# A change to a kernel

A Trainium2 kernel in raw Bass. Each change is traced through the code before it is run; then its result is given, and at the end why.

## The inputs

From the reference program:

~~~python
D_MODEL = 1024
BATCH = 1
SEQ = 512
DEPTH = 2
GRID_W = 64
CTX_LEN = 256
N_EVEN = (DEPTH + 1) // 2
N_ODD = DEPTH // 2
RNN_WIDTH = D_MODEL // 2
LRU_HEADS = 8
LRU_HEAD_DIM = RNN_WIDTH // LRU_HEADS
LRU_CONV = 4
LRU_C = 8.0
LRU_A_MIN = 0.9
LRU_A_MAX = 0.999
HYENA_WIDTH = D_MODEL // 2
HYENA_ORDER = 2
HYENA_SHORT_CONV = 3
FILTER_EMB = 33
FILTER_HIDDEN = 64
HYENA_DECAY_TARGET = 1e-2
HYENA_FAST_PCT = 0.3
HYENA_SLOW_PCT = 1.5
HYENA_SHIFT = 0.05
IN_WIDTH = 2 * RNN_WIDTH + (HYENA_ORDER + 1) * HYENA_WIDTH
CONF_KERNEL = 31
N_EXPERTS = 16
EC_CAPACITY = 2
EXPERT_FF = 1024
N_MOD = 6
EPS = 1e-6
DEPTH_2 = 1
N_MIXERS = 4
MIX_WIDTH = 256
HEAD_DIM = 64
N_HEADS = 4
NORM_EPS = 1e-6
NEG_INF = -1e30
GDN_CONV = 4
GDN_CHUNK = 64
SG_CHUNK = 128
SG_GROUPS = 4
SG_GROUP_DIM = MIX_WIDTH // SG_GROUPS
RWKV_DECAY_RANK = 64
RWKV_A_RANK = 64
RWKV_GN_EPS = 64e-5
RW_WIDTH = 3 * MIX_WIDTH + RWKV_DECAY_RANK + RWKV_A_RANK
NSA_KV_DIM = HEAD_DIM
NSA_CMP_LEN = 32
NSA_SEL_BLOCK = 64
def setup_inputs(seed=0):
    out = dict(first_inputs(seed))
    for name, value in second_inputs(seed + 1).items():
        if name != "x":
            out[name + "_2"] = value
    return out
def setup_inputs(seed=0):
    import zlib
    import numpy as np
    out = dict(_drawn_inputs(seed))
    spreads = {}
    factors = {'conv_a_b': 2.772,
     'lru_br': 51.932,
     'lru_bi': 27.395,
     'conv_b_b': 6.671,
     'filt_freq': 2.904,
     'cf_b1': 8.0,
     'cf_dw_b': 7.293,
     'cf_ln_b': 8.0,
     'cf_b2': 8.0,
     'sg_ln_gain_2': 4.685,
     'sg_ln_bias_2': 32.819,
     'sg_b_s_2': 3.004,
     'rw_w_up_2': 3.293,
     'rw_a0_2': 5.545,
     'rw_k_k_2': 136.26,
     'rw_k_a_2': 3.283,
     'rw_gn_bias_2': 8.0,
     'nsa_cmp_pos_2': 4.99,
     'gdn_norm_2': 2.736,
     'rw_gn_gain_2': 2.978}
    for name, (base, spread) in spreads.items():
        noise = np.random.default_rng([zlib.crc32(name.encode()), seed]).standard_normal(out[name].shape)
        drawn = base * np.exp(spread * noise) if base else spread * noise
        out[name] = jnp.asarray(drawn.astype(out[name].dtype))
    for name, factor in factors.items():
        out[name] = (out[name] * factor).astype(out[name].dtype)
    return out
~~~

## The kernel

This version passes the check below. Parts that the changes do not touch are left out, as marked.

~~~python
import itertools
import math
import numpy as np
import concourse.bass as bass
from concourse import mybir
F32 = mybir.dt.float32
ALU = mybir.AluOpType
ACT = mybir.ActivationFunctionType
AXX = mybir.AxisListType.X
P = 128
T = 512
D = 1024
KD = D // P
# ... lines 14 to 40 left out
VEC = [("norm1_g", 16), ("norm2_g", 16), ("b_mod", 96), ("conv_a_w", 16), ("conv_a_b", 4),
# ... lines 42 to 46 left out
       ("final_gain_2", 8), ("c", 8), ("c_ctx", 8),
# ... lines 48 to 54 left out
CONST = [("ident", 128), ("ones", 128), ("sign", 128), ("signs", 1), ("blk1", 128), ("i64", 64), ("strict", 64), ("incl", 64),
# ... lines 56 to 64 left out
def shape_constants():
# ... lines 66 to 71 left out
    put("ones", np.ones((P, P)))
# ... lines 73 to 136 left out
class Kernel:
    def __init__(self, nc, a, known):
# ... lines 139 to 143 left out
        self.X = sb("residual", [P, KD, T])
        self.H = sb("normed", [P, KD, T])
# ... lines 146 to 152 left out
        self.RS = [self.R, self.SQ[:, 0, :]]
# ... lines 154 to 157 left out
        self.bank = [nc.alloc_psum_tensor(f"bank{i}", [P, 512], F32) for i in range(8)]
# ... lines 159 to 164 left out
    def up(self, sem, name=None, step=1):
        s = self.sem(sem)
        self.count[sem] += step
        if name is not None:
            assert name not in self.counted, name
            self.counted[name] = (sem, self.count[sem])
        return s, step
    def at(self, name):
        sem, value = self.known[name] if self.known else ("vector", 1)
        return self.sem(sem), value
# ... lines 175 to 177 left out
    def act(self, ins, name=None):
        ins.then_inc(*self.up("scalar", name))
        self.nc.scalar.wait_ge(self.sems["scalar"], self.count["scalar"])
    def pool(self, ins, name):
        ins.then_inc(*self.up("pool", name))
    def mm(self, out, lhsT, rhs, start=True, stop=True):
        return self.nc.tensor.matmul(out, lhsT, rhs, start=start, stop=stop, skip_group_check=True)
# ... lines 185 to 191 left out
    def vector_of(self, name, i=0, n=1, parts=P):
        o = VOFF[name] + i
        return self.V[0:parts, o:o + n]
    def con(self, name, i=0, n=None, p0=0, p1=P):
        o = COFF[name] + i
        return self.C[p0:p1, o:o + (n if n is not None else dict(CONST)[name] - i)]
# ... lines 198 to 232 left out
def strips_tensor(k, name, c, kd, src, b):
    t = k.nc.tensor
    t.wait_ge(*k.at(f"{name}.sq{c}"))
    for g in range(4):
        ins = k.mm(k.bank[b][32 * g:32 * g + 32, 0:P], k.con("ones", 0, 32), src[:, g * P:(g + 1) * P], c == 0, c == kd - 1)
    ins.then_inc(*k.up("tensor", f"{name}.sum{c}"))
def square_scalar(k, name, c, dst, src, ready, scale=1.0):
    k.nc.scalar.wait_ge(*k.at(ready))
    k.act(k.nc.scalar.activation(dst, src, ACT.Square, scale=scale), f"{name}.sq{c}")
def root_table_scalar(k):
    k.act(k.nc.scalar.activation(k.SM[:, 63:64], k.con("ones", 0, 1), ACT.Sqrt))
# ... lines 244 to 250 left out
def apart_vector(k, name, i=0, rows=None, strip="strip"):
    rows = k.RT[:, i, :] if rows is None else rows
    k.vec(k.nc.vector.tensor_tensor(fm3(k.RS[i][:, :], 4), rows.unsqueeze(1).broadcast_to([P, 4, P]),
# ... lines 254 to 258 left out
def spread_tensor(k, name, b, i=0):
    t = k.nc.tensor
    t.wait_ge(*k.at(f"{name}.strips"))
    k.mm(k.bank[b][:, :], k.con("ones"), k.RS[i][:, :]).then_inc(*k.up("tensor", f"{name}.spread"))
def modulated_vector(k, name, norm, b, src, slot, dst):
    v = k.nc.vector
    v.wait_ge(*k.at(f"{norm}.spread"))
# ... lines 266 to 268 left out
def rms_tensor(k, name, kd, n, b=7):
    for c in range(kd):
        k.nc.tensor.wait_ge(*k.at(f"{name}.sq{c}"))
        k.mm(k.bank[b][:, 0:n], k.con("ones"), k.SQ[:, c % 2, 0:n], c == 0, c == kd - 1).then_inc(
# ... lines 273 to 277 left out
def modulate_scalar(k, name, shift, dst):
    for c in range(KD):
        k.nc.scalar.wait_ge(*k.at(f"{name}.scaled{c}"))
        k.act(k.nc.scalar.activation(dst(c), dst(c), ACT.Identity, bias=shift(c)), f"{name}.shifted{c}")
def gain_vector(k, slot, norm, off, layer, scale_chunk, r=0):
    v = k.nc.vector
    k.vec(v.tensor_scalar(k.GA[:, slot, :], k.MOD[:, layer, scale_chunk:scale_chunk + 8, r], 1.0, None, ALU.add))
    k.vec(v.tensor_tensor(k.GA[:, slot, :], k.GA[:, slot, :], k.vector_of(norm, off, 8), ALU.mult))
# ... lines 286 to 365 left out
def pair_scalar(k, f, name, i):
    k.nc.scalar.wait_ge(*k.at(f"{name}.a{i}"))
    k.act(k.nc.scalar.copy(f.u[:, 1 + i % 2, :], k.bank[f.banks[i % 2][0]][:, LOW]), f"{name}.p{i}")
# ... lines 369 to 383 left out
def pair_vector(k, f, name, i, gate, last, between=None):
    v = k.nc.vector
    a, b = (k.bank[n] for n in f.banks[i % 2])
    x0, x1, u = k.X[:, 2 * i, :], k.X[:, 2 * i + 1, :], f.u[:, 0, :]
# ... lines 388 to 416 left out
def dwconv_vector(k, dst, src, n, wname, w0, stride, ntap, lead, bname=None, b0=0, name=None):
    v, last = k.nc.vector, [j for j in range(ntap) if j != lead][-1]
    bias = None if bname is None else k.vector_of(bname, b0)
    if bias is None:
        k.vec(v.tensor_scalar(dst[:, 0:n], src[:, 0:n], k.vector_of(wname, w0 + lead * stride), None, ALU.mult))
    else:
        k.vec(v.tensor_scalar(dst[:, 0:n], src[:, 0:n], k.vector_of(wname, w0 + lead * stride), bias, ALU.mult, ALU.add))
    for j in range(ntap):
        d = j - lead
        if d:
            lo, hi = max(0, -d), min(n, n - d)
            k.vec(v.scalar_tensor_tensor(out=dst[:, lo:hi], in0=src[:, lo + d:hi + d], scalar=k.vector_of(wname, w0 + j * stride),
# ... lines 429 to 447 left out
def softplus_scalar(k, name, x, tmp):
# ... lines 449 to 451 left out
    k.act(s.activation(tmp, tmp, ACT.Exp, scale=-1.0), f"{name}.exp")
# ... lines 453 to 501 left out
def mods_vector(k, g):
# ... lines 503 to 505 left out
    bias = k.vector_of("b_mod", 48 * layer + 16 * i, 16).rearrange("p (q j) -> p q j", q=4)
# ... lines 507 to 516 left out
        self.both = at.sb("filt_both", [P, RW])
# ... lines 518 to 526 left out
class Mixer:
    def __init__(self, k):
        at = Place(k.nc, k.base)
# ... lines 530 to 551 left out
        self.wm = k.X[:, :, :].rearrange("p (s c) t -> p s (c t)", s=2)
# ... lines 553 to 561 left out
def data_loads(k, m):
# ... lines 563 to 565 left out
    s.dma_start(k.X[:, :, :], a["x_fm"].rearrange("p (k t) -> p k t", k=KD)).then_inc(*k.up("x_in", "x.in", 16))
# ... lines 567 to 612 left out
def constants_tensor(k, b, count):
    for _ in range(count):
        k.mm(k.bank[b][:, 0:NFIRST - 1], k.con("ones"), k.C[:, 0:NFIRST - 1])
def taps_tensor(k, f, o):
    t, bank = k.nc.tensor, k.bank
# ... lines 618 to 633 left out
def bins_tensor(k, f, o):
    t, bank = k.nc.tensor, k.bank
    t.wait_ge(*k.at(f"sp.parts{o}.1"))
    for j in range(9):
# ... lines 638 to 646 left out
        else:
            for n in range(2):
                k.mm(b[0:1, :], k.con("signs"), f.parts[:, 0, n, :], n == 0, False)
            ins = k.mm(b[0:1, :], k.con("ones", 0, 1, 0, 1), f.edge[:, :], False, True)
        ins.then_inc(*k.up("tensor", f"sp.bins{o}.{j}"))
        yield
def sine_vector(k, ps, layer, dst, name):
    v, f = k.nc.vector, k.vector_of(f"filt_freq{layer}", parts=FHID)
    k.vec(v.tensor_scalar(dst, ps, k.vector_of(f"filt_b{layer + 1}", parts=FHID), f, ALU.add, ALU.mult))
# ... lines 656 to 662 left out
def opening_vector(k, m, f):
    v, bank, SPL = k.nc.vector, k.bank, k.SPL
# ... lines 665 to 668 left out
    k.vec(v.memset(f.hid[FHID:FHID + 1, 1, :], 1.0), "sp.ones")
    v.wait_ge(*k.at("vecs"))
    k.vec(v.tensor_scalar(SPL[:, 0, :], k.vector_of("lru_lam", 0, 8), -1.0, None, ALU.mult), "rate.in")
# ... lines 672 to 697 left out
    for c in range(KD):
        scaled_vector(k, "mc", c, m.xc[:, c, :], 1, m.rc[:, :], m.xc[:, c, :])
        scaled_vector(k, "mx", c, k.X[:, c, :], 0, k.R[:, :], k.H[:, c, :])
# ... lines 701 to 713 left out
    v, bank, q, parts = k.nc.vector, k.bank, f.q, f.parts
# ... lines 715 to 734 left out
def opening_scalar(k, m, f):
# ... lines 736 to 739 left out
    k.act(s.activation(k.cs[:, :, 0], k.vector_of("c", 0, 8), ACT.Silu))
    k.act(s.activation(k.cs[:, :, 1], k.vector_of("c_ctx", 0, 8), ACT.Silu), "cond")
    k.act(s.activation(k.SM[:, 62:63], k.vector_of("c", 0, 1), ACT.Sin, scale=0.0))
# ... lines 743 to 754 left out
    squares_scalar(k, "rx", lambda c: k.X[:, c, :], range(3), T)
    root_scalar(k, "rc", TC, m.rc)
    squares_scalar(k, "rx", lambda c: k.X[:, c, :], range(3, KD), T)
    root_scalar(k, "rx", T, k.R)
    for j in range(KD + 4):
        if j < 9:
            kept_scalar(k, m, 0, j)
        if j >= 4:
            c = j - 4
            s.wait_ge(*k.at(f"mc.scaled{c}"))
            k.act(s.activation(m.xc[:, c, :], m.xc[:, c, :], ACT.Identity, bias=k.MOD[:, 0, c, 1:2]), f"mc.shifted{c}")
            s.wait_ge(*k.at(f"mx.scaled{c}"))
            k.act(s.activation(k.H[:, c, :], k.H[:, c, :], ACT.Identity, bias=k.MOD[:, 0, c, 0:1]), f"mx.shifted{c}")
# ... lines 768 to 776 left out
def kept_scalar(k, m, o, j):
    s, ps = k.nc.scalar, k.bank[j % 4]
    s.wait_ge(*k.at(f"sp.bins{o}.{j}"))
    if j == 0:
        k.act(s.copy(m.kf[:, o, 8, :], ps[:, :]))
    parts = P if j < 8 else 1
    k.act(s.copy(m.kf[0:parts, o, j, :], ps[0:parts, :]), f"sp.kept{o}.{j}")
# ... lines 784 to 819 left out
    t, bank = k.nc.tensor, k.bank
# ... lines 821 to 832 left out
def unit_scalar(k, m, u):
    s, bank = k.nc.scalar, k.bank
# ... lines 835 to 838 left out
    for d in range(2):
        k.act(s.activation(tmp[:, d, :], bank[2 * d][:, 0:n], ACT.Sigmoid, bias=k.vector_of("lru_br", d * KR + c)))
        k.act(s.activation(q[:, d, 1, :], bank[2 * d + 1][:, 0:n], ACT.Sigmoid, bias=k.vector_of("lru_bi", d * KR + c)),
              f"lu{u}.gates" if d else None)
    for d in range(2):
        j = d * KR + c
        k.act(s.activation(q[:, d, 0, :], tmp[:, d, :], ACT.Tanh, scale=k.SPL[:, 1, j:j + 1]))
        k.act(s.activation(tmp[:, d, :], tmp[:, d, :], ACT.Exp, scale=k.SPL[:, 2, j:j + 1]))
    for d in range(2):
        k.act(s.activation(q[:, d, 2, :], q[:, d, 0, :], ACT.Sqrt, scale=-1.0), f"lu{u}.root{d}")
# ... lines 849 to 873 left out
    t, bank = k.nc.tensor, k.bank
# ... lines 875 to 885 left out
def hyena_turn_scalar(k, m, o):
    k.nc.scalar.wait_ge(*k.at(f"hy{o}.turned"))
    k.nc.scalar.wait_ge(*k.at("lu7.done"))
    for q in range(4):
        k.act(k.nc.scalar.copy(m.zt[:, q, :], k.bank[q][:, :]), f"hy{o}.time{q}")
def hyena_bins_tensor(k, m, o):
    t, bank = k.nc.tensor, k.bank
# ... lines 893 to 903 left out
    v, bank, kf, sd = k.nc.vector, k.bank, m.kf, m.sd
# ... lines 905 to 917 left out
    t, bank = k.nc.tensor, k.bank
# ... lines 919 to 926 left out
def hyena_out_vector(k, m, o, c):
    v, z, b = k.nc.vector, m.pr[:, 8 + c, :], k.bank[c]
    front, back = z[:, 0:T // 2], z[:, T - 1:T // 2 - 1:-1]
    bias = k.vector_of("filt_bias", 4 * o + c)
# ... lines 931 to 980 left out
def out_vector(k, m, experts):
# ... lines 982 to 984 left out
    for i in range(KD):
        v.wait_ge(*k.at(f"wo.mm{i}"))
        k.vec(v.scalar_tensor_tensor(out=k.X[:, i, :], in0=k.bank[4 + i % 4][:, :], scalar=k.MOD[:, 0, 16 + i, 0:1],
                                     in1=k.X[:, i, :], op0=ALU.mult, op1=ALU.add), f"wo.out{i}")
# ... lines 989 to 991 left out
def mixer0_sync(k, m, experts):
# ... lines 993 to 1019 left out
    p.dma_start(k.X[:, :, :], a["x_fm"].rearrange("p (k t) -> p k t", k=KD)).then_inc(*k.up("x_in", "x.again", 16))
# ... lines 1021 to 1106 left out
def mixer0_scalar(k, m):
# ... lines 1108 to 1120 left out
    for c in range(KD):
        square_scalar(k, "e0.n", c, k.H[:, c, :], k.X[:, c, :], f"wo.out{c}")
# ... lines 1123 to 1125 left out
class Experts:
    def __init__(self, k, layer):
        L, at = f"_{layer}", Place(k.nc, k.base)
# ... lines 1129 to 1137 left out
        self.late, self.both = work[0:NE, 576:576 + CAP], work[0:NE, 640:640 + CAP]
# ... lines 1139 to 1164 left out
        up = [(i, q, e, j) for i in range(NPAIR) for e in range(2) for j in range(2) for q in (1, 3)]
        down = [(i, 2, f, j) for i in range(NPAIR) for f in range(2) for j in range(2)]
        self.order = sorted(up + down, key=lambda x: x[0])
        self.unit = {x: n for n, x in enumerate(self.order)}
        self.halved = (NRING, len(self.order) - 2, len(self.order) - 1)
    def used(self, n):
        i, q, e, j = self.order[n]
# ... lines 1172 to 1175 left out
def unit_sync(k, m, n, h=None):
    i, q, e, j = m.order[n]
# ... lines 1178 to 1187 left out
def experts_sync(k, m, early):
    p, last = k.nc.sync, len(m.order)
# ... lines 1190 to 1222 left out
def route_sums_tensor(k, m, c, squares):
# ... lines 1224 to 1227 left out
    for left, src in ((m.rg[:, c, :], k.X[:, c, :]), (m.rg[:, KD, :], squares)):
# ... lines 1229 to 1231 left out
    if c == 0:
        ins = k.mm(b[:, P:P + NE], k.con("ones"), m.sh[:, :], False, True)
    ins.then_inc(*k.up("tensor", f"{m.name}.n.sum{c}"))
def route_tensor(k, m):
    t, bank, name = k.nc.tensor, k.bank, m.name
# ... lines 1237 to 1254 left out
    for n in range(NT - 1):
        k.mm(slots[:, n + 1:NT, :, :], k.con("ones"), mark[:, n:n + 1, :, :].broadcast_to([P, NT - 1 - n, 2, NE]), False, False)
# ... lines 1257 to 1259 left out
def tokens_tensor(k, m, n):
    t = k.nc.tensor
    for h in range(2):
        if n >= 2:
            t.wait_ge(*k.at(f"{m.name}.ht{n - 2}.{h}"))
        for c in range(4):
            ins = k.turn(k.bank[4 + (2 * n + h) % 4][:, c * P:(c + 1) * P], k.X[:, 4 * h + c, n * P:(n + 1) * P])
        ins.then_inc(*k.up("tensor", f"{m.name}.h_tm{n}.{h}"))
def route_scalar(k, m):
    s, bank, name = k.nc.scalar, k.bank, m.name
    s.wait_ge(*k.at(f"{name}.mean"))
    k.act(s.activation(m.rs[:, :], m.rs[:, :], ACT.Sqrt), f"{name}.root")
    k.act(s.activation(k.SM[:, 62:63], k.con("ones", 0, 1), ACT.Exp))
    s.wait_ge(*k.at(f"{name}.centred"))
    k.act(s.activation(m.pb[:, :, :], m.pb[:, :, :], ACT.Exp), f"{name}.exp")
    for n in range(NT):
        for h in range(2):
            s.wait_ge(*k.at(f"{name}.h_tm{n}.{h}"))
            k.act(s.activation(m.ht[:, n, 512 * h:512 * h + 512], bank[4 + (2 * n + h) % 4][:, :], ACT.Identity,
                               scale=m.rs[:, n:n + 1]), f"{name}.ht{n}.{h}")
        s.dma_start(k.a[f"rows{m.layer}"][n * P:(n + 1) * P, :], m.ht[:, n, :]).then_inc(*k.up(f"{name}.rows{n}", f"{name}.kept{n}", 16))
def route_vector(k, m):
    v, bank, name, SM = k.nc.vector, k.bank, m.name, k.SM
# ... lines 1283 to 1387 left out
def gather_scalar(k, m, i, h):
# ... lines 1389 to 1391 left out
    for c in range(4 * h, 4 * h + 4):
# ... lines 1393 to 1395 left out
        k.act(k.nc.scalar.activation(m.xs[:, c, :], b[:, (c % 4) * P:(c % 4 + 1) * P], ACT.Identity,
                                     bias=k.MOD[:, m.layer, 24 + c, 0:1], scale=k.GA[:, 2, c:c + 1]),
# ... lines 1398 to 1425 left out
    t, bank = k.nc.tensor, k.bank
# ... lines 1427 to 1430 left out
def hidden_scalar(k, m, i, e):
    k.nc.scalar.wait_ge(*k.at(f"{m.name}.hidden{i}.{e}"))
    k.act(k.nc.scalar.copy(m.hst[:, e, :, :], fm3(k.bank[2 + e][:, :], 4)), f"{m.name}.hst{i}.{e}")
# ... lines 1434 to 1444 left out
def scatter_vector(k, m, i, chunks=range(KD)):
    v = k.nc.vector
    for c in chunks:
        v.wait_ge(*k.at(f"{m.name}.scatter{i}.{c}"))
        k.vec(v.scalar_tensor_tensor(out=k.X[:, c, :], in0=scatter_bank(k, i, c)[:, :], scalar=k.MOD[:, m.layer, 40 + c, 0:1],
                                     in1=k.X[:, c, :], op0=ALU.mult, op1=ALU.add), f"{m.name}.add{i}.{c}")
# ... lines 1451 to 1470 left out
def down_scalar(k, m, i, f):
    k.nc.scalar.wait_ge(*k.at(f"{m.name}.down{i}.{f}.1"))
    k.act(k.nc.scalar.copy(m.yy[:, 512 * f:512 * f + 512], k.bank[f][:, :]))
    for c in range(4 * f, 4 * f + 4):
        k.here_as(f"{m.name}.yy{i}.{c}", "scalar")
def down_part_scalar(k, m, i, f, g):
    o = 512 * f + 256 * g
    k.nc.scalar.wait_ge(*k.at(f"{m.name}.down{i}.{f}.1.{g}"))
    k.act(k.nc.scalar.copy(m.yy[:, o:o + 256], k.bank[1 + g][:, 0:256]))
# ... lines 1480 to 1482 left out
    t, bank = k.nc.tensor, k.bank
# ... lines 1484 to 1577 left out
        at = Place(k.nc, k.base)
        self.wm = at.sb("cf_wmod", [P, 8, 2048])
        low, at = at.then(), Place(k.nc, k.base + 14 * 8192)
# ... lines 1581 to 1635 left out
def expand_scalar(k, m):
    s, f, gs = k.nc.scalar, m.fast, m.gs
    for i in range(KD):
        a, b = (k.bank[n] for n in EXPAND_BANKS[i % 2])
        bias = k.vector_of("cf_b1", KD + i)
        s.wait_ge(*k.at(f"c1.a{i}"))
        if i in SEVEN:
            k.act(s.copy(f.u[:, 1:3, :].rearrange("p e t -> p (e t)"), a[:, :]), f"c1.p{i}")
            s.wait_ge(*k.at(f"c1.b{i}"))
            k.act(s.copy(m.q[:, :], b[:, :]), f"c1.q{i}")
# ... lines 1646 to 1654 left out
def expand_vector(k, m):
    v, f, u, gs = k.nc.vector, m.fast, m.u, m.gs
    rows, half = T // GRID_W, (CF_K - 1) // 2
    tap = lambda d, c: k.vector_of("cf_dw_w", (half + d) * KD + c)
# ... lines 1659 to 1661 left out
    for i in range(KD):
        y, bias = m.y[:, i, :], k.vector_of("cf_b1", i)
# ... lines 1664 to 1681 left out
        k.vec(v.tensor_scalar(y, u[:, :], tap(0, i), k.vector_of("cf_dw_b", i), ALU.mult, ALU.add))
# ... lines 1683 to 1705 left out
    t, bank = k.nc.tensor, k.bank
# ... lines 1707 to 1738 left out
def mixer1_scalar(k, m):
# ... lines 1740 to 1747 left out
    for c in range(KD):
        s.wait_ge(*k.at(f"cf.normed{c}"))
        k.act(s.activation(k.H[:, c, :], m.y[:, c, :], ACT.Silu, bias=k.vector_of("cf_ln_b", c), scale=k.vector_of("cf_ln_g", c)),
              f"cf.ready{c}")
    s.wait_ge(*k.at("cf.shift"))
    for c in range(KD):
        k.act(s.activation(k.X[:, c, :], k.X[:, c, :], ACT.Identity, bias=k.SM[:, c:c + 1]), f"cf.raised{c}")
    root_table_scalar(k)
    for i in range(1, KD // 2 + 1):
        if i < KD // 2:
            pair_scalar(k, m.fast, "c2", i)
        for c in (2 * i - 2, 2 * i - 1):
            square_scalar(k, "e1.n", c, m.y[:, c, :], k.X[:, c, :], f"c2.out{c}")
    fence(k, "layer1", "scalar")
def mixer1_vector(k, m, experts):
    v, bank = k.nc.vector, k.bank
    gain_vector(k, 0, "norm1_g", 8, 1, 8)
    strips_vector(k, "c0", KD, 3)
    modulated_vector(k, "c0", "c0", 2, lambda c: k.X[:, c, :], 0, lambda c: k.H[:, c, :])
# ... lines 1767 to 1771 left out
    v.wait_ge(*k.at("cm.spread"))
# ... lines 1773 to 1775 left out
    v.wait_ge(*k.at("cn.spread"))
# ... lines 1777 to 1780 left out
    k.vec(v.tensor_tensor(k.SM[:, 0:8], k.MOD[:, 1, 16:24, 0], k.vector_of("cf_b2", 0, 8), ALU.mult), "cf.shift")
# ... lines 1782 to 1794 left out
        at = Place(k.nc, k.base)
# ... lines 1796 to 1811 left out
        self.at, self.til, self.qt, self.aq, self.kh = (d.sb("delta_" + n, [P, 4, T]) for n in ("at", "til", "qt", "aq", "kh"))
# ... lines 1813 to 1815 left out
        self.z3, self.up = self.ys[:, 4, :], self.ys[:, 5, 0:256]
# ... lines 1817 to 1847 left out
    t, H = k.nc.tensor, k.H
# ... lines 1849 to 1882 left out
def fast_scalar(k, m):
    s, early = k.nc.scalar, early_scalar(k, m)
    s.wait_ge(*k.at("small.mm"))
    k.act(s.copy(m.sl[:, :], k.bank[6][0:96, :]), "small.raw")
    for i in range(1, NPAIRS):
# ... lines 1888 to 1891 left out
        k.act(s.copy(m.fu[:, 1 + i % 2, :], a[:, LOW]), f"w2.p{i}")
        next(early, None)
        s.wait_ge(*k.at(f"w2.c{i}"))
        k.act(s.copy(m.pj[:, 2 * i, LOW], a[:, LOW]), f"w2.c11.{i}")
# ... lines 1896 to 1905 left out
    v, H, ft, early = k.nc.vector, k.H, m.ft, early_vector(k, m)
# ... lines 1907 to 1933 left out
def early_vector(k, m):
    v, PJ, SL, SM = k.nc.vector, m.pj, m.sl, k.SM
    x, t1, t2, t3, lw = SL[0:4, :], m.vv[0:4, 0, :], m.vv[0:4, 1, :], m.kv[0:4, 0, :], m.kv[:, 1, :]
    k.vec(v.tensor_scalar(x, x, k.vector_of("gdn_dt_bias_2", parts=4), None, ALU.add), "gdt.in")
# ... lines 1938 to 1954 left out
    for c in range(7):
# ... lines 1956 to 1958 left out
        k.vec(v.scalar_tensor_tensor(out=y, in0=lw, scalar=k.vector_of("rw_mu_2", c), in1=y, op0=ALU.mult, op1=ALU.add),
# ... lines 1960 to 1962 left out
def early_scalar(k, m):
# ... lines 1964 to 1967 left out
    k.act(s.activation(SM[0:4, 0:1], k.vector_of("gdn_a_log_2", parts=4), ACT.Exp))
# ... lines 1969 to 2029 left out
    t, H, a, b = k.nc.tensor, k.H, k.bank[3], k.bank[7]
# ... lines 2031 to 2064 left out
def open_scalar(k, g, j):
    s, row = k.nc.scalar, g.rows[:, j % 2, :]
    s.wait_ge(*k.at(f"gates.mm{j}"))
    if j >= 2:
        s.wait_ge(*k.at(f"gates.stored{j - 2}"))
    k.act(s.activation(row, k.bank[(3, 7)[j % 2]][:, :], ACT.Sigmoid), f"gates.open{j}")
    s.dma_start(k.a["gates"][j], row).then_inc(*k.up(f"gate{j % 2}", f"gates.stored{j}", 16))
def open_pair_scalar(k, g, i):
# ... lines 2073 to 2076 left out
    for e in range(2):
        s.dma_start(k.a["gates"][j + e], g.rows[:, e, :]).then_inc(*k.up(f"gate{e}", f"gates.stored{j + e}", 16))
def gate_pair_scalar(k, g, i):
# ... lines 2080 to 2087 left out
    k.act(s.copy(g.p, k.bank[3][:, LOW]), f"gates.p{i}")
# ... lines 2089 to 2092 left out
    for e in range(2):
        s.wait_ge(*k.at(f"gates.stored{FAST + 2 * i - 2 + e}"))
# ... lines 2095 to 2125 left out
def gate_pair_vector(k, g, i):
# ... lines 2127 to 2137 left out
    for e in range(2):
        v.wait_ge(*k.at(f"gates.stored{FAST + 2 * i - 2 + e}"))
# ... lines 2140 to 2153 left out
    v, H, t = k.nc.vector, k.H, g.t
# ... lines 2155 to 2187 left out
def head_mean_vector(k, name, b, scale, eps, rt):
    k.nc.vector.wait_ge(*k.at(f"{name}.strips"))
    k.vec(k.nc.vector.tensor_scalar(rt, k.bank[b][:, 0:P], scale, eps, ALU.mult, ALU.add), f"{name}.mean")
# ... lines 2191 to 2199 left out
def head_spread_tensor(k, m, name, i, rs, b):
    k.nc.tensor.wait_ge(*k.at(f"{name}.roots"))
    k.mm(k.bank[b][:, :], m.heads[:, (i + 1) * P:(i + 2) * P], rs).then_inc(*k.up("tensor", f"{name}.spread{i}"))
def head_square_scalar(k, name, after, dst, src, scale=1.0):
    k.nc.scalar.wait_ge(*k.at(after))
    k.act(k.nc.scalar.activation(dst, src, ACT.Square, scale=scale), name)
# ... lines 2206 to 2210 left out
def head_scaled_vector(k, name, i, x, gain, b):
    v = k.nc.vector
    v.wait_ge(*k.at(f"{name}.spread{i}"))
# ... lines 2214 to 2226 left out
def to_rows_scalar(k, name, b, dst):
    yield
    k.nc.scalar.wait_ge(*k.at(f"{name}.turned"))
    k.act(k.nc.scalar.copy(dst, k.bank[b][:, :]), f"{name}.rows")
def squares_of(m):
    return m.kh[:, 0, :], m.kh[:, 1, :], m.bv[:, 0, :], m.bv[:, 1, :]
def gdn_prepare_tensor(k, m, filler):
    t, bank, PJ, SL = k.nc.tensor, k.bank, m.pj, m.sl
# ... lines 2235 to 2248 left out
    for p in range(2):
# ... lines 2250 to 2252 left out
        k.mm(bank[1][:, :], k.con("selb", p * P, P, 32, 36), SL[32:36, :]).then_inc(*k.up("tensor", f"gp{p}.spread"))
# ... lines 2254 to 2290 left out
def gdn_prepare_vector(k, m):
    v, bank, PJ, SL, SM = k.nc.vector, k.bank, m.pj, m.sl, k.SM
# ... lines 2293 to 2305 left out
    for p in range(2):
        q, key, val = PJ[:, p, :], PJ[:, 2 + p, :], PJ[:, 4 + p, :]
        yield
        v.wait_ge(*k.at(f"gp{p}.spread"))
# ... lines 2310 to 2354 left out
def gdn_finish_vector(k, m):
# ... lines 2356 to 2360 left out
    for p in range(2):
        y = m.ys[:, p, :]
        head_scaled_vector(k, "gf", p, y, k.vector_of("gdn_norm_2"), 0)
# ... lines 2364 to 2366 left out
    t, bank, PJ = k.nc.tensor, k.bank, m.pj
# ... lines 2368 to 2400 left out
def rwkv_prepare_scalar(k, m):
    s, bank, PJ = k.nc.scalar, k.bank, m.pj
    lw, L, aa, e = PJ[:, 12, :], PJ[:, 13, :], k.mrow[:, :], k.R[:, :]
    wa = PJ[:, RK + 6, :]
    for p in range(2):
        head_square_scalar(k, f"rp.sq{p}", f"rw.mixed{2 + p}", m.kv[:, p, :], PJ[:, RK + 2 + p, :], k.vector_of("rw_k_k_2", p))
# ... lines 2407 to 2409 left out
    for p in range(2):
        yield
        s.wait_ge(*k.at(f"rp{p}.pre"))
        k.act(s.activation(lw, bank[4][:, :], ACT.Sigmoid, bias=k.vector_of("rw_w0_2", p)))
        k.act(s.activation(aa, bank[5][:, :], ACT.Sigmoid, bias=k.vector_of("rw_a0_2", p)), f"rp{p}.gates")
# ... lines 2415 to 2422 left out
        k.act(s.activation(L, L, ACT.Exp, scale=-1.0), f"rp{p}.exp2")
# ... lines 2424 to 2428 left out
def rwkv_prepare_vector(k, m):
    v, bank, PJ = k.nc.vector, k.bank, m.pj
# ... lines 2431 to 2434 left out
    for p in range(2):
# ... lines 2436 to 2442 left out
        v.wait_ge(*k.at(f"rp.spread{p}"))
        k.vec(v.scalar_tensor_tensor(out=kk, in0=key, scalar=k.vector_of("rw_k_k_2", p), in1=bank[6][:, :], op0=ALU.mult, op1=ALU.mult))
        k.vec(v.tensor_scalar(e, aa, 1.0, k.vector_of("rw_k_a_2", p), ALU.subtract, ALU.mult))
        k.vec(v.scalar_tensor_tensor(out=key, in0=e, scalar=1.0, in1=key, op0=ALU.add, op1=ALU.mult))
        k.vec(v.tensor_tensor(aa, aa, kk, ALU.mult))
        k.vec(v.scalar_tensor_tensor(out=e, in0=r, scalar=k.vector_of("rw_r_k_2", p), in1=key, op0=ALU.mult, op1=ALU.mult),
# ... lines 2449 to 2503 left out
def rwkv_finish_vector(k, m):
# ... lines 2505 to 2512 left out
    for p in range(2):
        y = m.ys[:, 4 + p, :]
        head_scaled_vector(k, "rf", p, y, k.vector_of("rw_gn_gain_2", p), 4)
        k.vec(v.scalar_tensor_tensor(out=y, in0=y, scalar=k.vector_of("rw_gn_bias_2", p), in1=m.ys[:, 6 + p, :],
# ... lines 2517 to 2528 left out
        self.tm, self.tt, self.mm = (PJ[:, n:n + 4, :] for n in (8, 12, 16))
# ... lines 2530 to 2615 left out
def levels_scalar(k, m, d, filler):
    s = k.nc.scalar
    for lv in range(1, LEVELS):
        for p in range(4):
            s.wait_ge(*k.at(f"lv{lv}.m{p}"))
            k.act(s.copy(d.mm[:, p, :], k.bank[ROWS_BANK[p]][:, :]), f"lv{lv}.mm{p}")
# ... lines 2622 to 2648 left out
    t, bank = k.nc.tensor, k.bank
# ... lines 2650 to 2688 left out
def chunks_scalar(k, m, d, filler):
    s = k.nc.scalar
    for n in range(NCH):
# ... lines 2692 to 2695 left out
        for p, y in enumerate((0, 1, 4, 5)):
            k.act(s.copy(m.ys[:, y, c], ob[:, p * CH:(p + 1) * CH]), f"ch.y{n}" if p == 3 else None)
def chunks_vector(k, m, d, filler):
    v, bank = k.nc.vector, k.bank
# ... lines 2700 to 2718 left out
def spatial_tensor(k, m, filler):
    t, bank, PJ = k.nc.tensor, k.bank, m.pj
# ... lines 2721 to 2743 left out
    for c in range(2):
        for j, r in enumerate(HALVES):
            k.mm(fm3(bank[4 + c][r, :], NT), k.con("ones", 0, 64, 0, 1),
# ... lines 2747 to 2754 left out
def spatial_scalar(k, m, filler):
# ... lines 2756 to 2765 left out
    for c in range(2):
        s.wait_ge(*k.at(f"sp.scaled{c}"))
        k.act(s.activation(PJ[:, SV + c, :], PJ[:, SV + c, :], ACT.Identity, bias=k.vector_of("sg_ln_bias_2", c)), f"sp{c}")
# ... lines 2769 to 2773 left out
def spatial_vector(k, m):
    v, bank, PJ = k.nc.vector, k.bank, m.pj
# ... lines 2776 to 2781 left out
    for c in range(2):
        head_scaled_vector(k, "sp", c, PJ[:, SV + c, :], k.vector_of("sg_ln_gain_2", c), c)
# ... lines 2784 to 2797 left out
    t, bank, PJ = k.nc.tensor, k.bank, m.pj
# ... lines 2799 to 2836 left out
    v, bank, PJ = k.nc.vector, k.bank, m.pj
# ... lines 2838 to 2879 left out
    t, bank = k.nc.tensor, k.bank
# ... lines 2881 to 2897 left out
    t, bank = k.nc.tensor, k.bank
# ... lines 2899 to 2907 left out
    t, bank = k.nc.tensor, k.bank
# ... lines 2909 to 2939 left out
def biased_vector(k, m, n):
    v, bank = k.nc.vector, k.bank
# ... lines 2942 to 2946 left out
    for e in range(2):
        (b0, b1, o), sc, ms = score_banks(k, n, e), m.sc[:, u + e, :], m.ms[:, u + e, :]
        slope = SLOPES[2 * hp + e]
        for b, dst, ps, far in ((0, sc[:, 0:n1], b0[:, 0:n1], k.con("dist", 384 - P * c, n1)),
                                (1, sc[:, 512:512 + n2], b1[:, o:o + n2], k.con("distw", 384 - n2, n2)),
                                (2, sc[:, 896:896 + NCMP], b1[:, 384:384 + NCMP], cd[:, c, 0:NCMP])):
            k.vec(v.tensor_tensor_reduce(out=dst, in0=ps, in1=far, scale=slope, scalar=3e38, op0=ALU.add, op1=ALU.min,
# ... lines 2954 to 2988 left out
def exponentials_scalar(k, m, n):
    s = k.nc.scalar
    c, hp, u = UNITS[n]
    for e in range(2):
        for b, (lo, hi) in enumerate(spans_of(c)):
            x = m.sc[:, u + e, lo:hi]
            s.wait_ge(*k.at(f"at{n}.biased{e}.{b}"))
            k.act(s.activation(x, x, ACT.Exp, scale=-1.0, bias=m.ms[:, u + e, b:b + 1], accum_out=m.ms[:, u + e, 3 + b:4 + b]),
                  f"at{n}.exp" if e and b == 2 else None)
def turned_weights_scalar(k, m, n):
# ... lines 2999 to 3001 left out
    for e in range(2):
        bb, pt = (k.bank[4 + 2 * e], k.bank[5 + 2 * e]), m.pt[:, e, :]
        s.wait_ge(*k.at(f"at{n}.turned{e}"))
        for o in range(0, j, 4):
            w = min(4, j - o)
            k.act(s.copy(pt[:, o * P:(o + w) * P], bb[o // 4][:, 0:w * P]))
        k.act(s.copy(pt[0:NCMP, j * P:(j + 1) * P], bb[j // 4][0:NCMP, (j % 4) * P:(j % 4 + 1) * P]), f"at{n}.pt{e}")
# ... lines 3009 to 3015 left out
    for n in range(1, len(UNITS)):
        if n + 1 < len(UNITS):
            exponentials_scalar(k, m, n + 1)
        turned_weights_scalar(k, m, n)
def merge_sync(k, m):
    p = k.nc.sync
    for j in range(len(ORDER) - 2, len(ORDER)):
        p.wait_ge(*k.at(f"gates.stored{j}"))
    for c in range(KD):
        if c >= 2:
            p.wait_ge(*k.at(f"mg.y{c - 2}.3"))
        p.dma_start(m.wm[:, c % 2, :, :], k.blocks("w_branch", c)).then_inc(*k.up(f"merge_w{c % 2}", f"mg.w{c}", 16))
        if c >= 2:
            p.wait_ge(*k.at(f"mg.out{c - 2}"))
        p.dma_start(m.sg[:, c % 2, :, :], k.a["gates"][4 * c:4 * c + 4].rearrange("q p t -> p q t")).then_inc(
            *k.up(f"merge_g{c % 2}", f"mg.g{c}", 16))
def branch_tensor(k, m, c, q):
    for i in range(2):
        ins = k.mm(k.bank[4 * (c % 2) + q][:, :], m.wm[:, c % 2, 2 * q + i, :], m.ys[:, 2 * q + i, :], i == 0, i == 1)
    ins.then_inc(*k.up("tensor", f"mg.y{c}.{q}"))
def merge_tensor(k, m):
    t = k.nc.tensor
    branch_tensor(k, m, 0, 3)
    for c in range(1, KD):
        t.wait_ge(*k.at(f"mg.w{c}"))
        if c >= 2:
            t.wait_ge(*k.at(f"mg.out{c - 2}"))
        for q in range(4):
            branch_tensor(k, m, c, q)
def merge_vector(k, m):
    v = k.nc.vector
    for c in range(KD):
        row, sg = m.mix[:, c, :], m.sg[:, c % 2, :, :]
        v.wait_ge(*k.at(f"mg.g{c}"))
        for q in range(4):
            v.wait_ge(*k.at(f"mg.y{c}.{q}"))
            y = k.bank[4 * (c % 2) + q][:, :]
            if q == 0:
                k.vec(v.tensor_tensor(row, sg[:, 0, :], y, ALU.mult))
            else:
                k.vec(v.tensor_tensor(sg[:, q, :], sg[:, q, :], y, ALU.mult))
                k.vec(v.tensor_tensor(row, row, sg[:, q, :], ALU.add), f"mg.out{c}" if q == 3 else None)
def second_sync(k, m):
    p = k.nc.sync
    fast_sync(k, m)
    gates_sync(k, m.gates)
    fence(k, "keys", "sync")
    merge_sync(k, m)
    fence(k, "attended", "sync")
    last = f"gates.mm{len(ORDER) - 1}"
    all_steps(pairs_sync(k, m.fast, "w3", [k.blocks("w_out_2", i) for i in range(KD)], (last, last)))
def second_tensor(k, m):
    t, bank = k.nc.tensor, k.bank
    t.wait_ge(*k.at("ws.scaled"))
    for c in range(KD):
        if c == 4:
            spread_tensor(k, "n2", 5, 1)
        ins = k.mm(bank[6][0:96, :], k.W[:, 0, c, 0:96], k.X[:, c, :], c == 0, c == KD - 1)
    ins.then_inc(*k.up("tensor", "small.mm"))
    spread_tensor(k, "n1", 4, 0)
    fast_tensor(k, m)
    fence(k, "proj2", "tensor")
    filler, d = gates_tensor(k, m.gates), Deltas(k, m)
    spatial_tensor(k, m, filler)
    weave(filler, gdn_prepare_tensor(k, m, filler), rwkv_prepare_tensor(k, m))
    next(filler)
    fence(k, "prepared", "tensor")
    levels_tensor(k, m, d, filler)
    fence(k, "inverse", "tensor")
    chunks_tensor(k, m, d, filler)
    fence(k, "states", "tensor")
    weave(most_of(filler), keys_tensor(k, m), gdn_finish_tensor(k, m), rwkv_finish_tensor(k, m))
    fence(k, "keys", "tensor")
    attention_tensor(k, m, filler)
    fence(k, "attended", "tensor")
    merge_tensor(k, m)
    fence(k, "merged", "tensor")
    def squares(i):
        for c in (2 * i - 2, 2 * i - 1) if i else ():
            strips_tensor(k, "n3", c, KD, k.H[:, c, :], 3)
    pairs_tensor(k, m.fast, "w3", m.mix, KD // 2, squares)
    squares(KD // 2)
    spread_tensor(k, "n3", 2)
def second_scalar(k, m):
    s, a = k.nc.scalar, k.a
    strips_scalar(k, "n1", 0)
    fast_scalar(k, m)
    fence(k, "proj2", "scalar")
    filler, d = gates_scalar(k, m.gates), Deltas(k, m)
    spatial_scalar(k, m, filler)
    s.dma_start(m.up[:, :], a["rw_up"]).then_inc(*k.up("rw_up", "rw.up", 16))
    weave(filler, gdn_prepare_scalar(k, m, filler), rwkv_prepare_scalar(k, m))
    next(filler)
    open_scalar(k, m.gates, EARLY - 1)
    fence(k, "prepared", "scalar")
    levels_scalar(k, m, d, filler)
    fence(k, "inverse", "scalar")
    chunks_scalar(k, m, d, filler)
    fence(k, "states", "scalar")
    s.dma_start(m.cw[:, :, :], a["cmp_w1"].rearrange("p (j h) -> p j h", j=32)).then_inc(*k.up("cmp_w1", "ky.w1", 16))
    s.dma_start(m.cw2[:, :], a["cmp_w2"]).then_inc(*k.up("cmp_w2", "ky.w2", 16))
    s.dma_start(m.cp[:, :], a["cmp_pos"]).then_inc(*k.up("cmp_pos", "ky.pos", 16))
    weave(most_of(filler), keys_scalar(k, m), gdn_finish_scalar(k, m), rwkv_finish_scalar(k, m))
    fence(k, "keys", "scalar")
    attention_scalar(k, m, filler)
    fence(k, "attended", "scalar")
    fence(k, "merged", "scalar")
    root_table_scalar(k)
    for i in range(KD // 2):
        if i:
            pair_scalar(k, m.fast, "w3", i)
            for c in (2 * i - 2, 2 * i - 1):
                square_scalar(k, "n3", c, k.H[:, c, :], k.X[:, c, :], f"w3.out{c}")
# ... lines 3129 to 3134 stand in the diff
    k.vec(v.tensor_tensor(g, k.vector_of("final_g", 0, 8), k.vector_of("final_g", 0, 8), ALU.mult))
    k.vec(v.tensor_scalar(g, g, EPS, None, ALU.add))
    k.vec(v.memset(e.rg[:, 0:KD, 0:16], 1.0))
    k.vec(v.tensor_copy(e.rg[:, 0:KD, 16:32], g.unsqueeze(2).broadcast_to([P, KD, 16])), "n1.weights")
    v.wait_ge(*k.at("ws"))
    w = k.W[:, 0, :, 0:96]
    k.vec(v.tensor_tensor(w, w, k.GA[:, 3, :].unsqueeze(2).broadcast_to([P, KD, 96]), ALU.mult), "ws.scaled")
def two_sums_tensor(k, e, c):
    t = k.nc.tensor
    t.wait_ge(*k.at(f"n1.sq{c}"))
    for g in range(4):
        ins = k.mm(k.bank[3][32 * g:32 * g + 32, 0:P], e.rg[:, c, :], k.H[:, c, g * P:(g + 1) * P], c == 0, c == KD - 1)
    ins.then_inc(*k.up("tensor", f"n1.sum{c}"))
def two_norms_vector(k):
    v, bank, r = k.nc.vector, k.bank, k.RT[:, 0, :]
    v.wait_ge(*k.at(f"n1.sum{KD - 1}"))
    k.vec(v.tensor_scalar(r, bank[3][:, 0:P], 1.0 / D, k.con("eps16"), ALU.mult, ALU.add), "n1.mean")
    v.wait_ge(*k.at("n1.root"))
    k.vec(v.reciprocal(r, r))
    apart_vector(k, "n2", 1, r, "strip16")
    apart_vector(k, "n1", 0, r)
    v.wait_ge(*k.at("n2.spread"))
    for c in range(KD):
        k.vec(v.scalar_tensor_tensor(out=k.H[:, c, :], in0=k.X[:, c, :], scalar=k.GA[:, 3, c:c + 1], in1=bank[5][:, :],
                                     op0=ALU.mult, op1=ALU.mult), f"n2.out{c}")
def small_vector(k, m):
    v, bank = k.nc.vector, k.bank
    v.wait_ge(*k.at("small.raw"))
    k.vec(v.tensor_tensor(m.sl[:, :], m.sl[:, :], bank[5][0:96, :], ALU.mult))
    v.wait_ge(*k.at("n1.spread"))
    for c in range(KD):
        k.vec(v.scalar_tensor_tensor(out=k.X[:, c, :], in0=k.X[:, c, :], scalar=k.vector_of("final_g", c), in1=bank[4][:, :],
                                     op0=ALU.mult, op1=ALU.mult))
def second_vector(k, m):
    v, bank = k.nc.vector, k.bank
    two_norms_vector(k)
    fast_vector(k, m)
    fence(k, "proj2", "vector")
    d = Deltas(k, m)
    spatial_vector(k, m)
    weave(None, gdn_prepare_vector(k, m), rwkv_prepare_vector(k, m))
    fence(k, "prepared", "vector")
    levels_vector(k, m, d)
    fence(k, "inverse", "vector")
    filler = gates_vector(k, m.gates)
    for _ in range(4 * (EARLY + INSIDE)):
        next(filler)
    chunks_vector(k, m, d, filler)
    fence(k, "states", "vector")
    weave(most_of(filler), keys_vector(k, m), gdn_finish_vector(k, m), rwkv_finish_vector(k, m))
    fence(k, "keys", "vector")
    attention_vector(k, m, filler)
    fence(k, "attended", "vector")
    merge_vector(k, m)
    fence(k, "merged", "vector")
    pair_inputs_vector(k, m.fast, m.mix)
    pair_weights_vector(k, m.fast, "w3", 1)
    for i in range(KD // 2):
# ... lines 3193 to 3201 stand in the diff
    mixer0, experts0, mixer1, experts1, second = Mixer(k), Experts(k, 0), Conformer(k), Experts(k, 1), Second(k)
    mixer0_vector(k, mixer0, experts0)
    experts_vector(k, experts0)
    mixer1_vector(k, mixer1, experts1)
    experts_vector(k, experts1, lambda: two_weights_vector(k, experts1))
    second_vector(k, second)
    mixer0_scalar(k, mixer0)
    experts_scalar(k, experts0, lambda c, ready: square_scalar(k, "c0", c, k.H[:, c, :], k.X[:, c, :], ready))
    mixer1_scalar(k, mixer1)
    experts_scalar(k, experts1, lambda c, ready: square_scalar(k, "n1", c, k.H[:, c, :], k.X[:, c, :], ready))
    second_scalar(k, second)
    mixer0_tensor(k, mixer0, experts0)
    def first_sums(c):
        strips_tensor(k, "c0", c, KD, k.H[:, c, :], 3)
    experts_tensor(k, experts0, first_sums)
    mixer1_tensor(k, mixer1, experts1)
    def both_sums(c):
        two_sums_tensor(k, experts1, c)
    experts_tensor(k, experts1, both_sums)
    second_tensor(k, second)
# ... lines 3222 to 3227 stand in the diff
    experts_sync(k, experts0, NEARLIER)
    fence(k, experts0.name, "sync")
    mixer1_sync(k, mixer1, experts1)
    fence(k, "layer1", "sync")
    experts_sync(k, experts1, range(5))
    p.wait_ge(*k.at(f"{experts1.name}.slots"))
# ... lines 3234 to 3243 stand in the diff
def weight_blocks(w):
    k, n = w.shape
    return np.ascontiguousarray(w.reshape(k // P, P, n // P, P).transpose(2, 1, 0, 3).reshape(n // P, P, -1))
def feature_major(x):
    t, d = x.shape
    return np.ascontiguousarray(x.T.reshape(d // P, P, t).transpose(1, 0, 2).reshape(P, -1))
def arrange(inp):
    A = {k: np.asarray(x) for k, x in inp.items()}
    vecs = np.zeros((P, NVEC), np.float32)
    for name, w in VEC:
        o = VOFF[name]
        if name in ("filt_freq0", "filt_freq1"):
            vecs[:FHID, o] = A["filt_freq"][0, int(name[-1])]
        elif name in ("filt_b1", "filt_b2"):
            vecs[:FHID, o] = A[name][0]
        elif name in ("gdn_a_log_2", "gdn_dt_bias_2"):
            vecs[:4, o] = A[name][0]
        elif name == "gdn_norm_2":
            vecs[:64, o] = A[name][0]
            vecs[64:, o] = A[name][0]
        else:
            vecs[:, o:o + w] = columns(A[name])
    f = {"vecs": vecs, "consts": shape_constants()}
    f["dft"], f["idft"], f["folded"], f["filt_z"], f["window"] = dft_constants()
    f["heads"] = head_constants()
    f["x_fm"] = feature_major(A["x"][0])
    f["ctx_fm"] = feature_major(A["ctx"][0])
    f["w_mod"] = A["w_mod"]
    f["w_in"] = weight_blocks(A["w_in"][0])
    lw = np.stack([A["lru_wr"][0], A["lru_wi"][0]], 2).reshape(2, 4, 2, 2, 64, 64)
    lw = lw.transpose(2, 4, 0, 1, 3, 5)
    lw = np.stack([lw[:, :, :, :, 0], lw[::-1, :, :, :, 1]], 4)
    f["lru_w"] = np.ascontiguousarray(lw.reshape(2, 64, 16, 64))
    f["filt_w1"], f["filt_w2"], f["filt_w3"], f["filt_b3"] = (A["filt_w1"][0], A["filt_w2"][0], A["filt_w3"][0],
                                                             A["filt_b3"][0:1])
    for n in ("w_out", "cf_w1", "cf_w2", "w_out_2"):
        f[n] = weight_blocks(A[n][0])
    f["router"] = np.ascontiguousarray(A["router"].reshape(2, KD, P, NE).transpose(0, 2, 1, 3).reshape(2, P, -1))
    f["exp_w2"] = A["exp_w2"].reshape(2, NPAIR, 2, 2, 4, P, 2, 2, 256).transpose(0, 1, 6, 3, 5, 7, 4, 2, 8).reshape(
        2, NPAIR, 2, 2, P, 4 * FF)
    for n in ("exp_w1", "exp_w3"):
        f[n] = A[n].reshape(2, NE, 2, 4, P, FF).transpose(0, 1, 2, 4, 3, 5).reshape(2, NE, 2, P, 4 * FF)
    w2 = A["w_in_2"][0]
    cols = np.r_[0:768, 776:3592, 3604:7956]
    f["w_in_2"] = weight_blocks(w2[:, cols])
    small = np.zeros((D, 96), np.float32)
    small[:, 0:4], small[:, 32:36], small[:, 64:76] = w2[:, 768:772], w2[:, 772:776], w2[:, 3592:3604]
    f["w_small"] = np.ascontiguousarray(small.reshape(KD, P, 96).transpose(1, 0, 2).reshape(P, -1))
    f["rw_up"] = np.concatenate([A["rw_w_up_2"][0], A["rw_a_up_2"][0]], 0)
    f["sg_w"] = np.ascontiguousarray(A["sg_w_s_2"][0].transpose(2, 0, 1).reshape(P, -1))
    f["sg_b"] = A["sg_b_s_2"][0].reshape(1, -1)
    f["cmp_w1"] = np.ascontiguousarray(A["nsa_cmp_w1_2"][0].reshape(2, 32, 64, 64).transpose(0, 2, 1, 3).reshape(P, -1))
    f["cmp_w2"] = A["nsa_cmp_w2_2"][0].reshape(P, 64)
    f["cmp_pos"] = np.ascontiguousarray(A["nsa_cmp_pos_2"][0].transpose(0, 2, 1).reshape(P, 32))
    f["w_branch"] = weight_blocks(A["w_branch_2"][0].reshape(D, D))
    return {k: np.ascontiguousarray(x) for k, x in f.items()}
def program(make, shapes):
    known, nc = {}, None
    for _ in range(2):
        nc = make()
        a = {n: nc.dram_tensor("in_" + n, shape, F32, kind="ExternalInput").ap() for n, shape in shapes.items()}
        a["gates"] = nc.dram_tensor("merge_gates", (4 * KD, P, T), F32, kind="Internal").ap()
        for layer in range(2):
            a[f"rows{layer}"] = nc.dram_tensor(f"token_rows{layer}", (T, D), F32, kind="Internal").ap()
        a["out"] = nc.dram_tensor("out_0", (P, KD * T), F32, kind="ExternalOutput").ap()
        counted = build(nc, a, known)
        assert not known or known == counted
        known = counted
    return nc
def kernel(**inputs):
    import concourse.bacc as bacc
    from concourse.bass_utils import run_bass_kernel_spmd
    f = arrange(inputs)
    nc = program(lambda: bacc.Bacc("TRN2", target_bir_lowering=False, num_devices=1, dynamic_dma_scratch_size=SCRATCH), {n: x.shape for n, x in f.items()})
    r = run_bass_kernel_spmd(nc, [{"in_" + n: x for n, x in f.items()}], core_ids=[0])
    out = r.results[0]["out_0"].reshape(P, KD, T)
    return np.ascontiguousarray(out.transpose(2, 1, 0).reshape(1, T, D))
~~~

## The check

Each version is built for the chip and then run in the instruction-level simulator with its race detector on. The run must end, and the outputs must be finite and agree with the reference within bounds. A version can fail by a data race, a semaphore race, a deadlock, NaN or inf, wrong values, a read of memory that it has not written, or a refusal by the build. The simulator fills memory that was never written with NaN and refuses most reads of bytes that still belong to an earlier tile.

## Change 1, to the kernel above

~~~diff
--- before.py
+++ after.py
@@ -3129,6 +3129,11 @@
     for c in (KD - 2, KD - 1):
         square_scalar(k, "n3", c, k.H[:, c, :], k.X[:, c, :], f"w3.out{c}")
     strips_scalar(k, "n3")
+    for c in BESIDE:
+        k.act(s.activation(k.X[:, c, :], k.X[:, c, :], ACT.Identity, scale=k.vector_of("final_gain_2", c)))
+    s.wait_ge(*k.at("n3.spread"))
+    k.act(s.copy(k.H[:, 0, :], k.bank[2][:, :]), "n3.beside")
+BESIDE = (0, 1, 2)
 def two_weights_vector(k, e):
     v, g = k.nc.vector, k.SM[:, 16:24]
     k.vec(v.tensor_tensor(k.GA[:, 3, :], k.vector_of("final_g", 0, 8), k.vector_of("norm_gain_2", 0, 8), ALU.mult))
@@ -3193,9 +3198,14 @@
         pair_vector(k, m.fast, "w3", i, lambda c: None, i == KD // 2 - 1)
     strips_vector(k, "n3", KD, 3)
     v.wait_ge(*k.at("n3.spread"))
-    for c in range(KD):
+    for c in range(len(BESIDE), KD):
         k.vec(v.scalar_tensor_tensor(out=k.X[:, c, :], in0=k.X[:, c, :], scalar=k.vector_of("final_gain_2", c), in1=bank[2][:, :],
                                      op0=ALU.mult, op1=ALU.mult), f"n3.out{c}")
+def last_pool(k):
+    g = k.nc.gpsimd
+    g.wait_ge(*k.at("n3.beside"))
+    for c in BESIDE:
+        k.pool(g.tensor_tensor(k.X[:, c, :], k.X[:, c, :], k.H[:, 0, :], ALU.mult), f"n3.out{c}")
 def build(nc, a, known):
     k = Kernel(nc, a, known)
     nc.sync.dma_start(k.V[:, :], a["vecs"]).then_inc(*k.up("vecs", "vecs", 16))
@@ -3222,6 +3232,7 @@
     for m in (experts0, experts1):
         rows_pool(k, m)
     levels_pool(k, second)
+    last_pool(k)
     p, out = nc.sync, a["out"].rearrange("p (k t) -> p k t", k=KD)
     mixer0_sync(k, mixer0, experts0)
     fence(k, "layer0", "sync")
@@ -3234,10 +3245,11 @@
     p.dma_start(k.W[:, 0, :, 0:96], a["w_small"].rearrange("p (k c) -> p k c", c=96)).then_inc(*k.up("w0", "ws", 16))
     fence(k, experts1.name, "sync")
     second_sync(k, second)
-    for c in range(KD):
+    order = (3, 4, 0, 5, 1, 6, 7, 2)
+    for c in order:
         p.wait_ge(*k.at(f"n3.out{c}"))
         p.dma_start(out[:, c, :], k.X[:, c, :]).then_inc(*k.up("out", f"stored{c}", 16))
-    p.wait_ge(*k.at(f"stored{KD - 1}"))
+    p.wait_ge(*k.at(f"stored{order[-1]}"))
     return k.counted
 def columns(x):
     return np.ascontiguousarray(x).reshape(-1, P).T
~~~

### Trace

1. The diff, hunk by hunk.
   - `second_scalar`: three in-place ScalarE scalings of `k.X[:, 0..2, :]`, a wait on `n3.spread`, then a copy of bank 2 to `k.H[:, 0, :]` named `n3.beside`. `BESIDE = (0, 1, 2)`.
   - `second_vector`: the final loop becomes c = 3..7.
   - New `last_pool`: waits `n3.beside`, then three `tensor_tensor` multiplies on `k.X[:, c, :]` with `k.H[:, 0, :]`, named `n3.out0..2` on semaphore `pool`.
   - `build`: `last_pool(k)` follows `levels_pool`.
   - `build`, end: stores go in the order 3, 4, 0, 5, 1, 6, 7, 2, and the last wait is on `stored2`.

2. Is X ready when ScalarE scales it? The last writers of chunks 0..7 are the `w3.out{c}` instructions on VectorE. The loop `for i in range(KD // 2)` squares chunks 0..5 and the following loop squares 6 and 7. Each `square_scalar` begins with `wait_ge(*k.at(ready))` on `w3.out{c}`. For c = 0, 1 and 2 the wait is therefore passed before the new code. ScalarE's own earlier reads of X are finished, because `k.act` waits for its own count after every instruction.

3. Does another engine still read X[0..2] unscaled? The tensor side of n3 takes `k.H[:, c, :]` in `strips_tensor`, and `pairs_tensor` takes `m.mix`. The printed `apart_vector` works on `k.RT` and `k.RS`. The final VectorE loop now starts at 3, so it does not touch 0..2. The interior of `pair_vector` is left out, but it names only X chunks 2i and 2i+1, and `w3.out7` has been waited for. No printed reader is left over.

4. Is the scaling legal? An ACTIVATE computes func(scale * in + bias), and a `[P, 1]` scale is an accepted operand. `vector_of("final_gain_2", c)` is one column of `k.V`, and `VEC` holds 8 columns for that name. Columns 0, 1 and 2 were previously read by VectorE through the same call. The shapes are [128, 512] in and out.

5. Can the copy overwrite `k.H[:, 0, :]` while squares are still read? `n3.sum0` reads it as the moving operand. `second_tensor` issues all sums through `squares(KD // 2)` and only then `spread_tensor(k, "n3", 2)`, whose matmul carries the increment `n3.spread`. The Trainium skill's TensorE page states that matmuls start and complete in program order, so the spread's completion covers the eight sums. ScalarE wrote H itself. The wait on `n3.spread` before the copy closes this.

6. Bank 2 itself: the spread writes [128, 512] fp32, one full bank. Its completion increment is waited for by both ScalarE and VectorE. No write to bank 2 follows it. The RAW edge exists on both readers.

7. Can both readers hit bank 2 together? ScalarE runs `s.copy(k.H[:, 0, :], k.bank[2][:, :])` after `n3.spread`, and VectorE runs the c = 3 product with `in1=bank[2][:, :]` after the same value. Nothing orders these two reads. The Trainium skill's PSUM page says that two engines on one bank and quadrant at once raise a collision on silicon, reads against reads included. That is a real hazard on hardware. In the check, neither access writes, both read settled bytes, and the result of either order is the same. Whether the race detector treats read against read as a bank conflict is not settled by any printed line, since the bodies that might show an existing ScalarE/VectorE pair on one bank (`pair_vector`, `fast_vector`) are cut. This remains the open risk.

8. GpSimd operands: X and H are both SBUF, fp32, [128, 512], and the engine performs `tensor_tensor`. PSUM is avoided precisely through the copy. Writing in place over `in0` is elementwise on equal patterns.

9. Ordering into GpSimd: `n3.beside` is the ScalarE count after the copy. The three scalings come before it, each waited for through `k.act`. One wait thus covers X[0..2] and H[0]. The VectorE writes of X are covered through ScalarE's `w3.out` waits. The three Pool instructions write disjoint chunks and none reads another's result, so the missing wait between them costs nothing. No Q7 core needs another core's output.

10. Names and counts: `up` asserts that a name is unique. `n3.out0..2` are now produced only by Pool and `n3.out3..7` only by VectorE, since `range(len(BESIDE), KD)` is 3..7. There is no duplicate and no gap. `program` builds twice, so `at` resolves `n3.out0` to `("pool", n)` on the second build. `BESIDE` is a module global, bound before `build` runs.

11. Could the waits form a cycle? Pool waits on ScalarE, ScalarE on TensorE's spread, and the spread on VectorE's strips. The new scalings come after `strips_scalar(k, "n3")`, so the root is issued first. VectorE never waits on Pool here. `last_pool` is last on its queue and holds nothing up behind it.

12. Stores: first c = 3 waits VectorE, third c = 0 waits Pool's first, and last c = 2 waits Pool's third. Each adds 16 to `out`, so `stored2` is 8 × 16 = 128. Only the full total can meet 128, so completion out of order is harmless. A final wait on `stored7` would have asked for 112, but `order[-1]` picks the right name.

13. Values: (X · gain) · spread replaces the fused product of the same factors. All of bank 2 is copied, so tokens 0..511 are present. The difference is at most fp32 rounding.

14. Weighing: waits cover every RAW, WAR and WAW edge, names and counts agree, and operands are legal. The riskiest new write is H[:, 0, :], closed by `s.wait_ge(*k.at("n3.spread"))`. The one doubt is the unordered pair of reads of bank 2. It carries no write, so a pass is the more likely result, with a bank conflict as the alternative.

Verdict before the run: it passes the check (chance of passing: 75 in 100).

### Result

The version failed with a data race.

~~~text
PsumBankConflict: PSUM bank conflict (core 0): Activation READ(bank2) and the earlier DVE READ(bank2) both use PSUM bank 2, partitions 0-31, and nothing orders them: the earlier instruction is DVE instruction #1778 and engine Activation is only synchronized with DVE instructions through #1777.
Prior Instruction I-4348 : DVE TensorScalarPtr wait:S[tensor]>=1019 out=[dt.float32@residual_set+1536:[[4096, 128], [1, 512]]] in=[dt.float32@residual_set+1536:[[4096, 128], [1, 512]], dt.float32@vecs_set+592:[[620, 128], [1, 1]], dt.float32@bank2_set:[[512, 128], [1, 512]]] op0=AluOpType.mult reverse0=False op1=AluOpType.mult reverse1=False apply_transpose=False is_tensor_scalar_addr=False is_scalar_tensor_tensor=True is_tensor_tensor_scan=False negate_second_output=False  update:S[vector]++1
Current Instruction I-6625 : ACT TensorCopy wait:S[tensor]>=1019 out=[dt.float32@normed_set:[[4096, 128], [1, 512]]] in=[dt.float32@bank2_set:[[512, 128], [1, 512]]]  update:S[scalar]++1
~~~

## Trying a fix

Step 7 found it: on `bank2`, the ScalarE copy (I-6625) and DVE #1778 (I-4348, chunk 3, offset 1536) both wait only for tensor 1019. A repair can order the two readers: VectorE should also wait for `n3.beside`, which already marks the copy.

~~~diff
--- before.py
+++ after.py
@@ -3199,4 +3199,5 @@
     strips_vector(k, "n3", KD, 3)
     v.wait_ge(*k.at("n3.spread"))
+    v.wait_ge(*k.at("n3.beside"))
     for c in range(len(BESIDE), KD):
         k.vec(v.scalar_tensor_tensor(out=k.X[:, c, :], in0=k.X[:, c, :], scalar=k.vector_of("final_gain_2", c), in1=bank[2][:, :],
~~~

All five VectorE reads of bank 2 now follow completion of the only ScalarE read. No cycle arises: the copy needs `n3.spread`, whose strips VectorE has issued before this wait. No count changes, and the name resolves on the second build. The remaining risk is a later fault that the conflict hid, in the Pool products or the reordered stores; their waits appear complete, so a pass is likely. Chance of passing: 91 in 100.

The patched version passed the check.

The pass confirms that ordering VectorE's products behind `n3.beside` cures the fault; the patched version was not run on a chip. It gives up the overlap of the ScalarE copy with VectorE's products. A ScalarE wait on `n3.out7` would also order them, but would hold back the copy and Pool. That no cycle arises rests in part on `strips_vector` and `strips_scalar`, whose bodies are left out; the run bears it out, since it ended.

## Why change 1 failed

The rule is in the Trainium skill's PSUM page: two engines on one bank and 32-partition quadrant at once collide, reads against reads included. Before the change VectorE alone read the final spread, so the wait on `n3.spread` was enough.

A chip would be at risk too. The page measures `PSUM_COLLISION`, status 1004 and mostly wrong data for colliding readers when the streams overlap. This kernel on a chip: not run.

The trace in hindsight. Step 7 found the pair and the rule, then assumed that "neither access writes" makes the pair harmless in the check, and called the question unsettled because other bodies are cut. Those bodies were not needed: the rule depends on engine, bank and quadrant, not on a write, and the result shows that the check reports such a pair as a data race.

Step 6 counted RAW edges only and passed over the same pair. Step 14 then ranked the H[0] write as riskiest and forecast a pass on "It carries no write". The patched version keeps that write and its wait as they were, and passes. The counts in steps 10 and 12 hold: c = 3..7 for VectorE, 8 × 16 = 128 and 7 × 16 = 112.

To carry over. When a change gives a second engine a read of a PSUM bank, look for an order between the two readers themselves, not only between each reader and the writer. A shared wait on the producing matmul releases both at once, and two accesses by different engines to one bank and quadrant, reads included, are a conflict when nothing orders them.
